# Reordering the last four Strassen–Winograd products of the SSM projection, and the post-processing that combines them

A Trainium2 kernel in Tile, reviewed for correctness before it was run.

## The reference

~~~python
import jax, jax.numpy as jnp
from jax import lax
import numpy as np
D_MODEL = 1024
BATCH = 1
SEQ = 1024
DEPTH = 1
SSM_HEADDIM = 64
SSM_HEADS = 16
SSM_INNER = SSM_HEADS * SSM_HEADDIM
SSM_GROUPS = 2
SSM_HPG = SSM_HEADS // SSM_GROUPS
SSM_STATE = 64
CONV_K = 4
CHUNK = 128
CONV_DIM = SSM_INNER + 2 * SSM_GROUPS * SSM_STATE
ATT_HEADS = 8
ATT_HEADDIM = 128
ATT_INNER = ATT_HEADS * ATT_HEADDIM
Q_BLOCK = 128
N_BRANCHES = 2
EPS = 1e-6
IN_SPLITS = (SSM_INNER, CONV_DIM, SSM_HEADS, ATT_INNER, ATT_INNER, ATT_INNER, ATT_INNER, ATT_HEADS, N_BRANCHES * D_MODEL)
IN_COLS = int(sum(IN_SPLITS))
kernel_name = "hybrid_ssd_fox_gated_block"
def _rmsnorm(x, w):
    xf = x.astype(jnp.float32)
    y = xf * lax.rsqrt(jnp.mean(xf * xf, axis=-1, keepdims=True) + EPS)
    return (y * w.astype(jnp.float32)).astype(x.dtype)
def _causal_depthwise_conv(u, w, b):
    ch = u.shape[-1]
    out = lax.conv_general_dilated(
        u, w[:, None, :].astype(u.dtype), window_strides=(1,), padding=[(CONV_K - 1, 0)],
        dimension_numbers=("NWC", "WIO", "NWC"), feature_group_count=ch)
    return out + b.astype(u.dtype)
def _ssd_branch(z, xbc, dt_raw, conv_w, conv_b, dt_bias, a_log, d_skip, ssm_norm_w):
    bsz, s, _ = xbc.shape
    g, r, p, n = SSM_GROUPS, SSM_HPG, SSM_HEADDIM, SSM_STATE
    nc = s // CHUNK
    xbc = jax.nn.silu(_causal_depthwise_conv(xbc, conv_w, conv_b))
    xs, bm, cm = jnp.split(xbc, [SSM_INNER, SSM_INNER + g * n], axis=-1)
    xs = xs.reshape(bsz, s, g, r, p)
    dt = jax.nn.softplus(dt_raw.astype(jnp.float32) + dt_bias.astype(jnp.float32)).reshape(bsz, s, g, r)
    a = dt * (-jnp.exp(a_log.astype(jnp.float32))).reshape(g, r)
    xdt = xs.astype(jnp.float32) * dt[..., None]
    xc = xdt.reshape(bsz, nc, CHUNK, g, r, p)
    bc = bm.astype(jnp.float32).reshape(bsz, nc, CHUNK, g, n)
    cc = cm.astype(jnp.float32).reshape(bsz, nc, CHUNK, g, n)
    ac = a.reshape(bsz, nc, CHUNK, g, r).transpose(0, 3, 4, 1, 2)
    a_cs = jnp.cumsum(ac, axis=-1)
    tril = jnp.tril(jnp.ones((CHUNK, CHUNK), dtype=bool))
    seg = a_cs[..., :, None] - a_cs[..., None, :]
    lmat = jnp.exp(jnp.where(tril, seg, -jnp.inf))
    cb = jnp.einsum("bclgn,bcsgn->bgcls", cc, bc)
    y_diag = jnp.einsum("bgrcls,bcsgrp->bclgrp", cb[:, :, None] * lmat, xc)
    decay_states = jnp.exp(a_cs[..., -1:] - a_cs)
    states = jnp.einsum("bclgn,bgrcl,bclgrp->bcgrpn", bc, decay_states, xc)
    states = jnp.concatenate([jnp.zeros_like(states[:, :1]), states], axis=1)
    cs = jnp.cumsum(jnp.pad(a_cs[..., -1], ((0, 0), (0, 0), (0, 0), (1, 0))), axis=-1)
    tril_c = jnp.tril(jnp.ones((nc + 1, nc + 1), dtype=bool))
    decay_chunk = jnp.exp(jnp.where(tril_c, cs[..., :, None] - cs[..., None, :], -jnp.inf))
    new_states = jnp.einsum("bgrzc,bcgrpn->bzgrpn", decay_chunk, states)
    prev_states = new_states[:, :-1]
    y_off = jnp.einsum("bclgn,bcgrpn,bgrcl->bclgrp", cc, prev_states, jnp.exp(a_cs))
    y = (y_diag + y_off).reshape(bsz, s, g, r, p) + d_skip.astype(jnp.float32).reshape(g, r)[..., None] * xs.astype(jnp.float32)
    y = y.reshape(bsz, s, SSM_INNER).astype(z.dtype)
    return _rmsnorm(y * jax.nn.silu(z), ssm_norm_w)
def _fox_branch(q, k, v, z, f_logit, b_f):
    bsz, s, _ = q.shape
    nb = s // Q_BLOCK
    q = q.reshape(bsz, s, ATT_HEADS, ATT_HEADDIM).transpose(0, 2, 1, 3)
    k = k.reshape(bsz, s, ATT_HEADS, ATT_HEADDIM).transpose(0, 2, 1, 3)
    v = v.reshape(bsz, s, ATT_HEADS, ATT_HEADDIM).transpose(0, 2, 1, 3)
    log_f = jax.nn.log_sigmoid(f_logit.astype(jnp.float32) + b_f.astype(jnp.float32))
    f_cum = jnp.cumsum(log_f, axis=1).transpose(0, 2, 1)
    scale = ATT_HEADDIM ** -0.5
    qb = q.reshape(bsz, ATT_HEADS, nb, Q_BLOCK, ATT_HEADDIM).transpose(2, 0, 1, 3, 4)
    fq = f_cum.reshape(bsz, ATT_HEADS, nb, Q_BLOCK).transpose(2, 0, 1, 3)
    qpos = jnp.arange(s, dtype=jnp.int32).reshape(nb, Q_BLOCK)
    kpos = jnp.arange(s, dtype=jnp.int32)
    def one_block(args):
        qi, fi, pi = args
        logits = jnp.einsum("bhqd,bhkd->bhqk", qi, k).astype(jnp.float32) * scale
        logits = logits + fi[..., :, None] - f_cum[..., None, :]
        logits = jnp.where(pi[:, None] >= kpos[None, :], logits, -jnp.inf)
        probs = jax.nn.softmax(logits, axis=-1).astype(v.dtype)
        return jnp.einsum("bhqk,bhkd->bhqd", probs, v)
    o = lax.map(one_block, (qb, fq, qpos))
    o = o.transpose(1, 0, 3, 2, 4).reshape(bsz, s, ATT_INNER)
    return o * jax.nn.silu(z)
def setup_inputs(seed: int = 0) -> dict:
    key = jax.random.key(seed)
    ks = jax.random.split(key, 20)
    d = D_MODEL
    x = jax.random.normal(ks[0], (BATCH, SEQ, d), jnp.float32)
    c = jax.random.normal(ks[1], (BATCH, d), jnp.float32)
    w_ada = jax.random.normal(ks[2], (d, 3 * d), jnp.float32) * d ** -0.5 * 0.5
    b_ada = jax.random.normal(ks[3], (3 * d,), jnp.float32) * 0.01
    norm_w = 1.0 + 0.05 * jax.random.normal(ks[4], (d,), jnp.float32)
    w_in = jax.random.normal(ks[5], (d, IN_COLS), jnp.float32) * d ** -0.5
    conv_w = jax.random.normal(ks[6], (CONV_K, CONV_DIM), jnp.float32) * 0.5
    conv_b = jax.random.normal(ks[7], (CONV_DIM,), jnp.float32) * 0.02
    dt0 = jnp.exp(jax.random.uniform(ks[8], (SSM_HEADS,), jnp.float32, np.log(1e-3), np.log(1e-1)))
    dt_bias = dt0 + jnp.log(-jnp.expm1(-dt0))
    a_log = jnp.log(jax.random.uniform(ks[9], (SSM_HEADS,), jnp.float32, 1.0, 16.0))
    d_skip = 1.0 + 0.1 * jax.random.normal(ks[10], (SSM_HEADS,), jnp.float32)
    ssm_norm_w = 1.0 + 0.05 * jax.random.normal(ks[11], (SSM_INNER,), jnp.float32)
    b_f = jnp.linspace(1.0, 6.0, ATT_HEADS, dtype=jnp.float32) + 0.1 * jax.random.normal(ks[12], (ATT_HEADS,), jnp.float32)
    b_gate = jax.random.normal(ks[13], (N_BRANCHES * d,), jnp.float32) * 0.01
    w_proj_ssm = jax.random.normal(ks[14], (SSM_INNER, d), jnp.float32) * SSM_INNER ** -0.5
    w_proj_att = jax.random.normal(ks[15], (ATT_INNER, d), jnp.float32) * ATT_INNER ** -0.5
    w_out = jax.random.normal(ks[16], (d, d), jnp.float32) * d ** -0.5
    final_norm_w = 1.0 + 0.05 * jax.random.normal(ks[17], (d,), jnp.float32)
    return {"x": x, "c": c, "w_ada": w_ada, "b_ada": b_ada, "norm_w": norm_w, "w_in": w_in,
            "conv_w": conv_w, "conv_b": conv_b, "dt_bias": dt_bias, "a_log": a_log, "d_skip": d_skip,
            "ssm_norm_w": ssm_norm_w, "b_f": b_f, "b_gate": b_gate, "w_proj_ssm": w_proj_ssm,
            "w_proj_att": w_proj_att, "w_out": w_out, "final_norm_w": final_norm_w}
def reference(x, c, w_ada, b_ada, norm_w, w_in, conv_w, conv_b, dt_bias, a_log, d_skip,
              ssm_norm_w, b_f, b_gate, w_proj_ssm, w_proj_att, w_out, final_norm_w):
    ada = jax.nn.silu(c) @ w_ada + b_ada
    shift, scale, gate = jnp.split(ada, 3, axis=-1)
    offsets = [int(o) for o in np.cumsum(IN_SPLITS)[:-1]]
    for _ in range(DEPTH):
        h = _rmsnorm(x, norm_w) * (1.0 + scale[:, None, :]) + shift[:, None, :]
        proj = jnp.einsum("bsd,de->bse", h, w_in)
        z_ssm, xbc, dt_raw, q, k, v, z_att, f_logit, g_logit = jnp.split(proj, offsets, axis=-1)
        y_ssm = _ssd_branch(z_ssm, xbc, dt_raw, conv_w, conv_b, dt_bias, a_log, d_skip, ssm_norm_w)
        y_att = _fox_branch(q, k, v, z_att, f_logit, b_f)
        g_ssm, g_att = jnp.split(jax.nn.sigmoid(g_logit + b_gate), N_BRANCHES, axis=-1)
        merged = g_ssm * jnp.einsum("bse,ed->bsd", y_ssm, w_proj_ssm) + g_att * jnp.einsum("bse,ed->bsd", y_att, w_proj_att)
        x = x + gate[:, None, :] * jnp.einsum("bsd,de->bse", merged, w_out)
    return _rmsnorm(x, final_norm_w)
_drawn_inputs = setup_inputs
def setup_inputs(seed=0):
    import zlib
    import numpy as np
    out = dict(_drawn_inputs(seed))
    spreads = {}
    factors = {'b_ada': 8.0,
     'norm_w': 4.486,
     'conv_b': 28.644,
     'd_skip': 200.0,
     'ssm_norm_w': 19.803,
     'b_gate': 32.01}
    for name, (base, spread) in spreads.items():
        noise = np.random.default_rng([zlib.crc32(name.encode()), seed]).standard_normal(out[name].shape)
        drawn = base * np.exp(spread * noise) if base else spread * noise
        out[name] = __import__('jax').numpy.asarray(drawn.astype(out[name].dtype))
    for name, factor in factors.items():
        out[name] = (out[name] * factor).astype(out[name].dtype)
    return out
~~~

## The kernel before

This version passed the check below.

Parts that the change does not touch are left out, as marked.

~~~python
from contextlib import ExitStack
import numpy as np
import concourse.bass as bass
import concourse.tile as tile
from concourse import mybir
from concourse.masks import make_identity
F32 = mybir.dt.float32
F32R = mybir.dt.float32r
AF = mybir.ActivationFunctionType
ALU = mybir.AluOpType
PSUM = bass.MemoryType.PSUM
DRAM = bass.MemoryType.DRAM
P = 128
S = 1024
D = 1024
NK = 8
NC = 8
SH = 16
AH = 8
EPS = 1e-6
QSCALE = 128 ** -0.5
BIG = 3.0e38
WU = 560
Z0, XB0, Q0, K0, ZA0, G0 = 0, 8, 18, 26, 34, 42
FIRST = (G0, G0 + 1, G0 + 2)
SPILL = (("q", 0), ("k", 0), ("k", 2), ("k", 4), ("q", 7), ("k", 5), ("k", 6), )
PSPILL = ()
SB = (3, 4, 3)
HCLOSE = 6
EARLY = {6: (1, 2), 7: (6,)}
ORDER = (1, 2, 6, 7, 5, 4, 3)
WPREP = {1: [('ps', 0)], 2: [('ps', 1)], 3: [('ps', 2)], 6: [('ps', 3), ('pa', 0)], 8: [('pa', 1)], 10: [('pa', 2), ('g', 0)], 12: [('pa', 3), ('g', 2), ('g', 3)], 11: [('g', 1)], 13: [('G', 0)], 15: [('o', 0)], 16: [('o', 1)], 17: [('o', 2)], 18: [('o', 3)]}
PREP = (6, 1, 0, 0, 0, 0, 0, 0, 1)
APRI, SPRI = 1000, 300
FILL = [[], [0, 2], [4, 5, 9], [1, 3, 6, 7, 8]]
PAIRS = [(G0 + 4, G0 + 5), (XB0 + 8, XB0 + 9), (G0 + 6, G0 + 7), (XB0, XB0 + 1), (Z0, Z0 + 1), (XB0 + 2, XB0 + 3),
# ... lines 37 to 41 left out
R_C, R_SHIFT, R_SCALE, R_NW, R_SNW, R_BG, R_CB, R_CW = 0, 8, 16, 24, 32, 40, 56, 66
NROWS = 106
def build(ctx, tc, t):
    nc = tc.nc
    V, A, G, PE, SP = nc.vector, nc.scalar, nc.gpsimd, nc.tensor, nc.sync
    const = ctx.enter_context(tc.tile_pool(name="const", bufs=1))
    wp = ctx.enter_context(tc.tile_pool(name="wp", bufs=1))
    evp = ctx.enter_context(tc.tile_pool(name="evp", bufs=1))
    dram = ctx.enter_context(tc.tile_pool(name="dram", bufs=1, space=DRAM))
    mmp = ctx.enter_context(tc.tile_pool(name="mmp", bufs=3, space=PSUM))
    def f32(ap):
        return ap.bitcast(F32)
    def ev(name):
        return evp.tile([P, 1028], F32, tag="ev", bufs=4, name=name)
# ... lines 56 to 59 left out
    def raw_tile():
        return wp.tile([P, WU], F32, tag="wr", bufs=4, name="wr")
    def hi_tile():
        return wp.tile([P, WU], F32R, tag="wh", bufs=5, name="wh")
    def lo_tile():
        return wp.tile([P, WU], F32R, tag="wl", bufs=5, name="wl")
# ... lines 66 to 69 left out
    def mm_tile():
        return mmp.tile([P, 512], F32, tag="mm", name="mm")
# ... lines 72 to 101 left out
    ident = const.tile([P, P], F32, name="ident")
    make_identity(nc, ident)
    ones = const.tile([P, P], F32, name="ones")
    V.memset(ones, 1.0)
    tri = const.tile([P, P], F32, name="tri")
    G.affine_select(out=tri, in_=ones, pattern=[[1, P]], channel_multiplier=-1, base=0,
                    compare_op=ALU.is_ge, fill=0.0)
    mhalf = const.tile([P, 8], F32, name="mhalf")
    V.memset(mhalf, -0.5)
    cols = const.tile([P, NROWS], F32, name="cols")
    hb = const.tile([P, 40], F32, name="hb")
    dskip = const.tile([P, 8], F32, name="dskip")
    f_scr = dram.tile([64, P], F32, name="f_scr")
    a_scr = dram.tile([P, P], F32, name="a_scr")
    e_scr = dram.tile([P, P], F32, name="e_scr")
    r_scr = dram.tile([8, P], F32, name="r_scr")
    o_scr = [dram.tile([P, S], F32, name=f"o_scr{h}") for h in range(AH)]
    g_scr = [dram.tile([P, S], F32, name=f"g_scr{j}") for j in range(16)]
    ws_scr = {(n, i, p): dram.tile([P, 512], F32, name=f"s{n}{i}_{p}")
              for n in ("ps", "pa", "o") for i in ((6, 7, 5, 3) if n != "o" else range(1, 8)) for p in range(4)}
    us_scr = [dram.tile([P, S], F32, name=f"us_scr{j}") for j in range(8)]
    m_scr = {}
    h_scr = [dram.tile([P, S], F32, name=f"h_scr{k}") for k in range(NK)]
    d_scr = dram.tile([P, 192], F32, name="d_scr")
    z_scr = [dram.tile([P, S], F32, name=f"z_scr{j}") for j in range(8)]
    za_scr = [dram.tile([P, S], F32, name=f"za_scr{j}") for j in range(8)]
    x_scr = [dram.tile([P, S], F32, name=f"x_scr{j}") for j in range(10)]
    u_scr = [dram.tile([P, S], F32, name=f"u_scr{j}") for j in range(8)]
    qk_scr = {(n, h): dram.tile([P, S], F32, name=f"{n}_scr{h}") for n, h in SPILL + PSPILL}
    v_scr = [[dram.tile([P, 4, 256], F32, name=f"v_scr{j}_{g}") for g in range(2)] for j in range(4)]
    hctx = ExitStack()
    hpool = hctx.enter_context(tc.tile_pool(name="hpool", bufs=1))
    hh = [hpool.tile([P, S], F32R, name=f"hh{k}") for k in range(NK)]
    hl = [hpool.tile([P, S], F32R, name=f"hl{k}") for k in range(NK)]
# ... lines 136 to 145 left out
    def w_in(n, i, p):
        if (n, i, p) in ws_scr:
            return unit(ws_scr[n, i, p], 512)
        return unit(t["w_" + n][p + 4 * (i == 4), i % 2 == 0 and 1 or 0], 512)
    with tc.tile_pool(name="st", bufs=1, side="right") as st, \
            tc.tile_pool(name="stp", bufs=1, space=PSUM) as stp:
        vrow = st.tile([NROWS, P], F32, name="vrow")
        SP.dma_start(out=vrow, in_=t["vecs"])
        xts, was, uraw = {}, {}, {}
        def load_x(*tbs):
            for tb in tbs:
                xts[tb] = st.tile([P, D], F32, tag="xt", bufs=8, name="xt")
                SP.dma_start(out=xts[tb], in_=t["x"][tb * P:(tb + 1) * P, :])
        def load_ada(g):
            was[g] = st.tile([P, 8, 256], F32, tag="wa", bufs=5, name="wa")
# ... lines 161 to 178 left out
        dsb = st.tile([P, 16], F32, name="dsb")
        SP.dma_start(out=dsb, in_=t["d_skip"].broadcast_to([P, 16]))
        vps = stp.tile([P, 512], F32, tag="tp", bufs=1, name="tp")
# ... lines 182 to 188 left out
        tc_ = st.tile([P, 8], F32, name="tc_")
# ... lines 190 to 195 left out
        ss = st.tile([P, 8], F32, name="ss")
        for tb in range(8):
# ... lines 198 to 200 left out
            rs = st.tile([P, 1], F32, tag="rs", bufs=8, name="rs")
# ... lines 202 to 204 left out
        av = st.tile([P, 8], F32, name="av")
        sv = st.tile([P, 8], F32, name="sv")
        ups = {}
        for i, (slab, hf) in enumerate([(slab, hf) for hf in range(2) for slab in FIRST]):
            ups[slab, hf] = mm_tile() if i < 3 else stp.tile([P, 512], F32, tag="um", bufs=3, name="um")
        uhl = {}
        for u in range(2):
            for slab in FIRST:
                if slab == FIRST[2]:
                    e = evp.tile([P, 1028], F32R, tag="ev", bufs=4, name="e2")
# ... lines 215 to 218 left out
        def ada_cols(k):
            cp = stp.tile([P, 512], F32, tag="cp", bufs=1, name="cp")
            acc = st.tile([P, 256], F32, tag="acc", bufs=2, name="acc")
# ... lines 222 to 234 left out
        def h_half(k, hf):
            fs = slice(hf * 512, (hf + 1) * 512)
            tp = stp.tile([P, 512], F32, tag="tp", bufs=1, name="tp")
# ... lines 238 to 240 left out
            xa = st.tile([P, 512], F32, tag="xa", bufs=4, name="xa")
# ... lines 242 to 263 left out
    dt = const.tile([P, NC, SH], F32, name="dt")
    acs = const.tile([P, NC, SH], F32, name="acs")
    dec = const.tile([P, NC, SH], F32, name="dec")
    ed = const.tile([P, NC, 8], F32, name="ed")
    fl = const.tile([P, P], F32, name="fl")
# ... lines 269 to 272 left out
    def v_slab(pair, dtf=None):
        vt = []
        def evac(tb, ps):
# ... lines 276 to 279 left out
            A.copy(out=vt[g][:, i:i + per, :], in_=ps[:, :, 0:256])
            if dtf is not None:
                V.tensor_copy(out=dtf[:, tb:tb + per, :], in_=ps[:, :, 256:280])
            if i + per == 4:
                SP.dma_start(out=v_scr[pair][g], in_=vt[g])
        if dtf is not None:
            with tc.issue_after(was["last"].ins):
                t_slab([t["w_v0"][u] for u in range(4)], 280, hh, hl, evac)
        else:
            t_slab([t["w_v"][pair - 1, u] for u in range(4)], 256, hh, hl, evac)
    with tc.tile_pool(name="pa", bufs=1, side="right") as pa, \
            tc.tile_pool(name="pap", bufs=1, space=PSUM) as pap:
# ... lines 292 to 318 left out
        def f_sums():
            ps = pap.tile([P, 512], F32, tag="pp", bufs=5, name="pp")
# ... lines 321 to 324 left out
        def ssm_sums():
# ... lines 326 to 331 left out
            ps = pap.tile([P, 512], F32, tag="pp", bufs=5, name="pp")
# ... lines 333 to 352 left out
        def pe_tile():
            return pa.tile([P, 512], F32, tag="pe", bufs=4, name="pe")
        def t_forms(k):
            th1, tl1, th2, tl2 = (pa.tile([P, S], F32R, name=f"t{n}{k}") for n in ("ha", "la", "hb", "lb"))
            b11, b12, b21, b22 = (pe_tile() if k % 2 == 0 else pa.tile([P, 512], F32, tag="sh", bufs=SB[1], name="sb")
# ... lines 358 to 371 left out
        def bank():
# ... lines 373 to 375 left out
            return pap.tile([P, 512], F32, tag="pp", bufs=5, name="pp")
        def c_pair(sa, sb, evac_a, evac_b):
# ... lines 378 to 381 left out
            def s_tile(tag, dtype, bufs):
                return pa.tile([P, 512], dtype, tag=tag, bufs=bufs, name=tag)
# ... lines 384 to 401 left out
            def prod(f, xs, k0, hf, ps=None):
                first, ps = ps is None, bank() if ps is None else ps
                hs = slice(hf * 512, (hf + 1) * 512)
                for k in range(4):
                    w = slice(k * P, (k + 1) * P)
                    xh, xl = xs[k0 + k]
                    PE.matmul(ps, lhsT=f[0][:, w], rhs=xh[:, hs], start=(first and k == 0), stop=False,
                              skip_group_check=True)
                    PE.matmul(ps, lhsT=f[0][:, w], rhs=xl[:, hs], start=False, stop=False, skip_group_check=True)
# ... lines 411 to 474 left out
        def w_sums(n, p, gb=None):
            def raw_in(sl, u):
                x = raw_tile()[:, :512]
                SP.dma_start(out=x, in_=t["w_" + n][sl, u])
                if gb is not None:
                    V.tensor_tensor(out=x, in0=x, in1=gb[:, 512 * (sl // 4):512 * (sl // 4) + 512],
                                                  op=ALU.mult)
                return x
            a11, a21, a22, a12 = raw_in(p, 0), raw_in(p + 4, 0), raw_in(p + 4, 1), raw_in(p, 1)
            s1, s2, s4 = (pa.tile([P, 512], F32, tag="sr", bufs=SB[0], name="sr") for _ in range(3))
# ... lines 485 to 488 left out
            outs = [(5, s1), (6, s2), (7, a21), (3, s4)]
            if gb is not None:
                outs += [(1, a11), (2, a12), (4, a22)]
            for i, x in outs:
# ... lines 493 to 511 left out
        for n, (sa, sb) in enumerate(PAIRS):
# ... lines 513 to 519 left out
            for wn, p in WPREP.get(n, ()):
                if wn == "g":
                    gb = out_gate(gb, p)
                elif wn == "G":
                    gb = gate_sum(gb)
                else:
# ... lines 526 to 530 left out
    with tc.tile_pool(name="sd", bufs=1, side="right") as sd, \
            tc.tile_pool(name="sdp", bufs=1, space=PSUM) as sdp:
        def sp():
            return sdp.tile([P, 512], F32, tag="sp", bufs=4, name="sp")
# ... lines 535 to 538 left out
        ch = [sd.tile([P, S], F32R, name=f"ch{g}") for g in range(2)]
        cl = [sd.tile([P, S], F32R, name=f"cl{g}") for g in range(2)]
        bs = [sd.tile([P, S], F32R, tag="m4", bufs=3, name="m4") for _ in range(2)]
# ... lines 542 to 550 left out
        cb = [sd.tile([P, NC, P], F32, name=f"cb{g}") for g in range(2)]
        bt = sd.tile([P, NC - 1, 2, P], F32R, name="bt")
# ... lines 553 to 566 left out
        def ssd_half(qd, hf, xs, ys, st32, sn):
            g = qd // 2
            gs = slice(g * 64, (g + 1) * 64)
            for c in range(4 * hf, 4 * hf + 4):
# ... lines 571 to 573 left out
                m4 = sd.tile([P, 2, 4, P], F32R, tag="m4", bufs=3, name="m4")
                ab = sd.tile([P, 4, P], F32, tag="ab", bufs=3, name="ab")
# ... lines 576 to 582 left out
                xps = sdp.tile([P, 512], F32, tag="xp", bufs=1, name="xp")
                for i in range(2):
                    PE.transpose(out=xps[:, i * P:(i + 1) * P], in_=xs[i][:, th], identity=ident)
                xr = sd.tile([P, 4, 256], F32R, tag="xr", bufs=2, name="xr")
# ... lines 587 to 590 left out
                xd = sd.tile([P, 256], F32, tag="xd", bufs=2, name="xd")
                V.tensor_tensor(out=h4(xd), in0=h4(xps[:, 0:256]), in1=hb4(dt), op=ALU.mult)
                if c < NC - 1:
                    xe = sd.tile([P, 256], F32, tag="xe", bufs=2, name="xe")
# ... lines 595 to 598 left out
                if c < NC - 1:
# ... lines 600 to 610 left out
                    sn = sd.tile([P, 256], F32R, tag="sn", bufs=2, name="sn")
# ... lines 612 to 619 left out
                if c > 0:
                    eb = sd.tile([P, 2, P], F32, tag="eb", bufs=2, name="eb")
# ... lines 622 to 643 left out
        sacc = sd.tile([P, S], F32, name="sacc")
        for qd in range(4):
            st32, sn = sd.tile([P, 256], F32, tag="st32", bufs=1, name="st32"), None
            for hf in range(2):
                hs = slice(hf * 512, (hf + 1) * 512)
                xs = [sd.tile([P, 512], F32, tag="xs", bufs=5, name="xs") for _ in range(2)]
                for i in range(2):
                    SP.dma_start(out=xs[i], in_=x_scr[2 * qd + i][:, hs])
                ys = sd.tile([P, 2, 512], F32, tag="ys", bufs=2, name="ys")
                with tc.high_priority(offset=SPRI):
                    sn = ssd_half(qd, hf, xs, ys, st32, sn)
                for i in range(2):
                    j = 2 * qd + i
                    zt = sd.tile([P, 512], F32, tag="zt", bufs=2, name="zt")
# ... lines 658 to 664 left out
                        A.activation(out=zt, in_=y, func=AF.Square)
                        V.tensor_tensor(out=sacc[:, hs], in0=sacc[:, hs], in1=zt, op=ALU.add)
                    SP.dma_start(out=u_scr[j][:, hs], in_=y)
            for f in FILL[qd]:
                fill[f]()
        rps = sp()
        for tb in range(8):
            PE.matmul(rps[:, 2 * tb:2 * tb + 1], lhsT=sacc[:, tb * P:(tb + 1) * P], rhs=ones[:, 0:1],
                      start=True, stop=True)
        rc = fl[:, 0:8]
        V.tensor_scalar(out=rc, in0=rps[:, 0:16].rearrange("p (a two) -> p a two", two=2)[:, :, 0],
                        scalar1=1.0 / 1024, scalar2=4 * EPS, op0=ALU.mult, op1=ALU.add)
        G.tensor_tensor(out=rc, in0=rc, in1=mhalf, op=ALU.pow)
        rtp = sp()
        PE.transpose(out=rtp[0:8, 0:P], in_=rc, identity=ident)
        rr = const.tile([8, P], F32, name="rr")
        V.tensor_copy(out=rr, in_=rtp[0:8, 0:P])
        SP.dma_start(out=r_scr, in_=rr)
    LO, HI = slice(0, 512), slice(512, 1024)
    rctx, finx = ExitStack(), ExitStack()
    m0p = rctx.enter_context(tc.tile_pool(name="m0p", bufs=1, side="right"))
    rb = m0p.tile([P, S], F32, tag="rb", bufs=1, name="rb")
    SP.dma_start(out=rb, in_=r_scr.rearrange("(o c) l -> o (c l)", o=1).broadcast_to([P, S]))
    def u_scaled(j):
        ut = ev("ut")
        SP.dma_start(out=ut[:, :S], in_=u_scr[j])
        V.scalar_tensor_tensor(out=ut[:, :S], in0=ut[:, :S], scalar=cols[:, R_SNW + j:R_SNW + j + 1], in1=rb,
                               op0=ALU.mult, op1=ALU.mult)
        SP.dma_start(out=us_scr[j], in_=ut[:, :S])
    banks = []
    def bank():
        banks.append(0)
        if not fpp or len(banks) % 8 in (1, 2, 3):
            return mm_tile()
        return fpp[0].tile([P, 512], F32, tag="pp", bufs=5, name="pp")
    fpp = []
    def fin_tile(tag, bufs, dtype=F32):
        return fin.tile([P, 512], dtype, tag=tag, bufs=bufs, name=tag)
    def tt_tile():
        return frp.tile([P, 512], F32, tag="tt", bufs=4, name="tt")
    def b_split(raw, eng=V):
        return split(raw, fin_tile("bh", 8, F32R), fin_tile("bl", 8, F32R), 512, eng)
    def b_form(i, b, early_t3=None):
        fs = []
        for k in range(4):
            b11, b12, b21, b22 = (b[q][k] if q in b else None for q in (11, 12, 21, 22))
            if i == 1:
                fs.append(b_split(b11))
            elif i == 2:
                fs.append(b_split(b21))
            elif i == 6:
                fs.append(b_t2(b11, b12, b22, b21))
            elif i == 7:
                t3 = tt_tile() if early_t3 is None else early_t3()
                V.tensor_tensor(out=t3, in0=b22, in1=b12, op=ALU.subtract)
                fs.append(b_split(t3))
            elif i == 5:
                fs.append(b_split(b11))
            elif i == 4:
                fs.append(b_split(b21))
            else:
                fs.append(b_split(b22))
        return fs
    def b_t2(b11, b12, b22, b21=None):
        t2 = tt_tile()
        V.tensor_tensor(out=b11, in0=b12, in1=b11, op=ALU.subtract)
        V.tensor_tensor(out=t2, in0=b22, in1=b11, op=ALU.subtract)
        f = b_split(t2)
        if b21 is not None:
            V.tensor_tensor(out=b21, in0=b21, in1=t2, op=ALU.subtract)
        return f
    RESULT = {2: (0, 0), 4: (1, 0), 3: (0, 1)}
    ONTO = {2: 1, 7: 6, 4: 6, 3: 5}
    def post(i, p, ps, x, held, done):
        if i == 1:
            x[p] = fin_tile("x1", 4)
            A.copy(out=x[p], in_=ps)
            held[1, p] = ps
        elif i == 6:
            V.tensor_tensor(out=ps, in0=ps, in1=x[p], op=ALU.add)
            A.copy(out=x[p], in_=ps)
            held[6, p] = ps
        elif i == 7:
            if (6, p) not in held:
                V.tensor_tensor(out=ps, in0=ps, in1=x[p], op=ALU.add)
                held[6, p] = ps
            held["u3", p] = fin_tile("u3", 4)
            A.copy(out=held["u3", p], in_=ps)
        elif i == 5:
            u3 = held.pop(("u3", p))
            V.tensor_tensor(out=u3, in0=ps, in1=u3, op=ALU.add)
            V.tensor_tensor(out=ps, in0=ps, in1=x[p], op=ALU.add)
            held[5, p] = ps
            done(1, 1, p, u3)
        else:
            done(*RESULT[i], p, ps)
    def prod_bank(i, p, held):
        ps = held.get((ONTO.get(i), p))
        return (bank(), True) if ps is None else (ps, False)
    def prod_c(i, n, bf, x, held, done, p=None):
        for p in range(4) if p is None else (p,):
            hi, lo = w_in(n, i, p)
            ps, new = prod_bank(i, p, held)
            for k in range(4):
                c = slice(k * P, (k + 1) * P)
                PE.matmul(ps, lhsT=hi[:, c], rhs=bf[k][0], start=(new and k == 0), stop=False, skip_group_check=True)
                PE.matmul(ps, lhsT=hi[:, c], rhs=bf[k][1], start=False, stop=False, skip_group_check=True)
                PE.matmul(ps, lhsT=lo[:, c], rhs=bf[k][0], start=False, stop=(k == 3), skip_group_check=True)
            post(i, p, ps, x, held, done)
    def loaded(tag, src):
        x = fin_tile(tag, 4) if tag in ("b12", "b22") else frp.tile([P, 512], F32, tag=tag, bufs=8, name=tag)
        SP.dma_start(out=x, in_=src)
        return x
    def b_quads(scr, qs):
        return {q: [loaded(f"b{q}", scr[k + 4 * (q > 20)][:, HI if q % 2 == 0 else LO]) for k in range(4)] for q in qs}
    def g_in(j, tk):
        gt = ev("gt")[:, :512]
        SP.dma_start(out=gt, in_=g_scr[j][:, HI if tk else LO])
        return gt
    sx, held = {}, {}
    def early(js):
        def piece(j, hs):
            e = raw_tile()[:, :512]
            SP.dma_start(out=e, in_=us_scr[j][:, hs])
            return e
        def form(i):
            fs = []
            for k in range(4):
                if i == 2:
                    e = piece(4 + k, LO)
                else:
                    e = piece(k, LO)
                    for q in {1: (), 6: (12, 22)}[i]:
                        V.tensor_tensor(out=e, in0=ub[q][k], in1=e, op=ALU.subtract)
                fs.append(b_split(e))
            return fs
        def done(ch, tk, p, ps):
            gt = g_in(p + 4 * ch, tk)
            V.scalar_tensor_tensor(out=gt, in0=gt, scalar=1.0, in1=ps, op0=ALU.add, op1=ALU.mult)
            m_scr[ch, tk, p] = dram.tile([P, 512], F32, name=f"m_scr{ch}{tk}{p}")
            SP.dma_start(out=m_scr[ch, tk, p], in_=gt)
        fs = {i: form(i) for i in js}
        if js == (6,):
            for p in range(4):
                hi, lo = w_in("ps", 6, p)
                ps = bank()
                for k in range(4):
                    c = slice(k * P, (k + 1) * P)
                    PE.matmul(ps, lhsT=hi[:, c], rhs=fs[6][k][0], start=(k == 0), stop=False)
                    PE.matmul(ps, lhsT=hi[:, c], rhs=fs[6][k][1], start=False, stop=False)
                    PE.matmul(ps, lhsT=lo[:, c], rhs=fs[6][k][0], start=False, stop=(k == 3))
                V.tensor_tensor(out=sx[p], in0=ps, in1=sx[p], op=ALU.add)
            return
        for p in range(4):
            mine = {}
            for i in js:
                prod_c(i, "ps", fs[i], sx, mine, done, p)
    with tc.tile_pool(name="at", bufs=1, side="right") as at, \
            tc.tile_pool(name="atp", bufs=1, space=PSUM) as atp:
        def qk_slab(h):
            qh, ql, kh, kl = (at.tile([P, S], F32R, tag=n, bufs=2, name=n) for n in ("qh", "ql", "kh", "kl"))
            def q_evac(hs, ps):
                A.activation(out=qh[:, hs], in_=ps, func=AF.Copy, scale=-QSCALE)
                V.scalar_tensor_tensor(out=ql[:, hs], in0=ps, scalar=-QSCALE, in1=f32(qh[:, hs]),
                                       op0=ALU.mult, op1=ALU.subtract)
            def k_evac(hs, ps):
                A.copy(out=kh[:, hs], in_=ps)
                V.tensor_tensor(out=kl[:, hs], in0=ps, in1=f32(kh[:, hs]), op=ALU.subtract)
            for n, slab, evac, hi, lo in (("q", Q0 + h, q_evac, qh, ql), ("k", K0 + h, k_evac, kh, kl)):
                if (n, h) in SPILL + PSPILL:
                    qt = ev("qt")
                    SP.dma_start(out=qt[:, :S], in_=qk_scr[n, h])
                    split(qt, hi, lo, S)
                else:
                    c_slab(t["w_c"], slab, hh, hl, evac)
            return qh, ql, kh, kl
        def z_load(h):
            zg = ev("zg")
            SP.dma_start(out=zg[:, :S], in_=za_scr[h])
            return zg
        def v_load(pair):
            vh, vl = [], []
            for g in range(2):
                vt = ev("vt")[:, :1024].rearrange("p (i c) -> p i c", i=4)
                SP.dma_start(out=vt, in_=v_scr[pair][g])
                vh.append(at.tile([P, 4, 256], F32R, tag="vh", bufs=3, name="vh"))
                vl.append(at.tile([P, 4, 256], F32R, tag="vl", bufs=3, name="vl"))
                split(vt, vh[g], vl[g], 4)
            return vh, vl
        def attend(h, q, vhl, zg):
            qh, ql, kh, kl = q
            vh, vl = vhl
            vs = slice((h % 2) * P, (h % 2 + 1) * P)
            fb = at.tile([P, S], F32, tag="fb", bufs=2, name="fb")
            SP.dma_start(out=fb, in_=f_scr[8 * h:8 * h + 8].rearrange("(o c) l -> o (c l)", o=1).broadcast_to([P, S]))
            for qq in (3, 2, 1, 0):
                prs = {}
                for b in (2 * qq + 1, 2 * qq):
                    n = (b + 1) * P
                    bs = slice(b * P, n)
                    G.affine_select(out=fb[:, bs], in_=fb[:, bs], pattern=[[-1, P]], channel_multiplier=1, base=0,
                                    compare_op=ALU.is_ge, fill=BIG)
                    pr = at.tile([P, S], F32, tag="pr", bufs=4, name="pr")
                    sm = at.tile([P, 2], F32, tag="sm", bufs=4, name="sm")
                    for n0 in range(0, n, 512):
                        n1 = min(n, n0 + 512)
                        lg = atp.tile([P, 512], F32, tag="lg", bufs=2, name="lg")
                        for i, (x, y) in enumerate(((qh, kh), (qh, kl), (ql, kh))):
                            PE.matmul(lg[:, :n1 - n0], lhsT=x[:, bs], rhs=y[:, n0:n1], start=(i == 0), stop=(i == 2))
                        V.tensor_tensor_reduce(out=pr[:, n0:n1], in0=lg[:, :n1 - n0], in1=fb[:, n0:n1], op0=ALU.add,
                                               op1=ALU.min, scale=1.0, scalar=BIG,
                                               accum_out=sm[:, n0 // 512:n0 // 512 + 1])
                    if n > 512:
                        V.tensor_tensor(out=sm[:, 0:1], in0=sm[:, 0:1], in1=sm[:, 1:2], op=ALU.min)
                    A.activation(out=pr[:, :n], in_=pr[:, :n], func=AF.Exp, scale=-1.0, bias=sm[:, 0:1],
                                 accum_out=sm[:, 1:2])
                    V.reciprocal(out=sm[:, 1:2], in_=sm[:, 1:2])
                    G.tensor_scalar(out=pr[:, :n], in0=pr[:, :n], scalar1=sm[:, 1:2], scalar2=0.5,
                                    op0=ALU.mult, op1=ALU.mult)
                    prs[b] = pr
                pv = atp.tile([P, 512], F32, tag="pv", bufs=1, name="pv")
                for jp in range(qq + 1):
                    last = jp == qq
                    w = 384 if last else 512
                    tp = atp.tile([P, 512], F32, tag="tp", bufs=2, name="tp")
                    blocks = [(2 * jp, 2 * qq, 0), (2 * jp, 2 * qq + 1, 128)]
                    blocks += [(2 * jp + 1, 2 * qq + 1, 256)] if last else [(2 * jp + 1, 2 * qq, 256),
                                                                           (2 * jp + 1, 2 * qq + 1, 384)]
                    for kb, b, o in blocks:
                        PE.transpose(out=tp[:, o:o + P], in_=prs[b][:, kb * P:(kb + 1) * P], identity=ident)
                    pth = at.tile([P, 512], F32R, tag="pth", bufs=2, name="pth")
                    ptl = at.tile([P, 512], F32R, tag="ptl", bufs=2, name="ptl")
                    A.copy(out=pth[:, :w], in_=tp[:, :w])
                    V.tensor_tensor(out=ptl[:, :w], in0=tp[:, :w], in1=f32(pth[:, :w]), op=ALU.subtract)
                    for kb in (2 * jp, 2 * jp + 1):
                        d = (kb % 2) * 256
                        o0 = 128 if (last and kb % 2) else 0
                        m = 256 - o0
                        for i, (x, y) in enumerate(((vh, pth), (vl, pth), (vh, ptl))):
                            PE.matmul(pv[:, o0:256], lhsT=x[kb // 4][:, kb % 4, vs], rhs=y[:, d:d + m],
                                      start=(kb == 0 and i == 0), stop=(kb == 2 * qq + 1 and i == 2))
                o = zg[:, qq * 256:(qq + 1) * 256]
                V.tensor_tensor(out=o, in0=pv[:, :256], in1=o, op=ALU.mult)
            SP.dma_start(out=o_scr[h], in_=zg[:, :S])
        prep = iter(range(8))
        for _ in range(PREP[-1]):
            u_scaled(next(prep))
        qkt = qk_slab(0)
        vv = v_load(0)
        for h in range(AH):
            if h == HCLOSE:
                hctx.close()
                fin = finx.enter_context(tc.tile_pool(name="fin", bufs=1))
            zg = z_load(h)
            with tc.high_priority(offset=APRI):
                attend(h, qkt, vv, zg)
            if h < AH - 1:
                if h % 2:
                    vv = v_load((h + 1) // 2)
                qkt = qk_slab(h + 1)
            if h in EARLY:
                early(EARLY[h])
                if 1 in EARLY[h]:
                    ub = b_quads(us_scr, (12, 22))
            for _ in range(PREP[h]):
                u_scaled(next(prep))
    frp = rctx.enter_context(tc.tile_pool(name="frp", bufs=1, side="right"))
    mq = {q: [frp.tile([P, 512], F32, tag="m", bufs=16, name="m") for _ in range(4)] for q in (11, 21, 22, 12)}
    with tc.tile_pool(name="finp", bufs=1, space=PSUM) as fpp_:
        fpp.append(fpp_)
        done_early = sum(EARLY.values(), ())
        b = {**ub, **b_quads(us_scr, (11, 21))}
        def ssm_done(ch, tk, p, ps):
            V.scalar_tensor_tensor(out=mq[11 + 10 * ch + tk][p], in0=g_in(p + 4 * ch, tk), scalar=1.0, in1=ps,
                                   op0=ALU.add, op1=ALU.mult)
        prep_u = True
        for i in ORDER:
            if i in done_early:
                continue
            if i in (5, 4) and prep_u:
                prep_u = False
                for p in range(4):
                    t2 = tt_tile()
                    V.tensor_tensor(out=b[11][p], in0=b[12][p], in1=b[11][p], op=ALU.subtract)
                    V.tensor_tensor(out=t2, in0=b[22][p], in1=b[11][p], op=ALU.subtract)
                    V.tensor_tensor(out=b[21][p], in0=b[21][p], in1=t2, op=ALU.subtract)
            prod_c(i, "ps", b_form(i, b, lambda: raw_tile()[:, :512]), sx, held, ssm_done)
        for ch, tk, p in m_scr:
            SP.dma_start(out=mq[11 + 10 * ch + tk][p], in_=m_scr[ch, tk, p])
        b = b_quads(o_scr, (11, 21, 12, 22))
        def att_done(ch, tk, p, ps):
            m = mq[11 + 10 * ch + tk][p]
            gt = g_in(8 + p + 4 * ch, tk)
            V.scalar_tensor_tensor(out=gt, in0=gt, scalar=1.0, in1=ps, op0=ALU.add, op1=ALU.mult)
            V.tensor_tensor(out=m, in0=m, in1=gt, op=ALU.add)
        held.clear()
        for i in ORDER:
            prod_c(i, "pa", b_form(i, b), sx, held, att_done)
        fw = frp.tile([P, S], F32, tag="fw", bufs=1, name="fw")
        SP.dma_start(out=fw, in_=t["final_norm_w"].broadcast_to([P, D]))
        rt = {}
        for tag, tk, hf in (("b11", 0, 0), ("b21", 1, 1), ("b12", 0, 1), ("b22", 1, 0)):
            for p in range(4):
                tb = 4 * tk + p
                rt[tb, hf] = loaded(tag, t["x"][tb * P:(tb + 1) * P, HI if hf else LO])
        qq = const.tile([P, 8, 2], F32, name="qq")
        def out_done(hf, tk, p, ps):
            tb = 4 * tk + p
            hs = HI if hf else LO
            last = (hf, tk) in ((1, 0), (0, 1))
            tm = ev("tm")
            ra, rz = rt[tb, hf], rt[tb, 1 - hf]
            V.tensor_tensor(out=ra, in0=ra, in1=ps, op=ALU.add)
            if not last:
                A.activation(out=tm[:, HI], in_=ra, func=AF.Square, accum_out=qq[:, tb, 0:1])
                V.tensor_scalar(out=qq[:, tb, 0:1], in0=qq[:, tb, 0:1], scalar1=1.0 / D, scalar2=EPS,
                                op0=ALU.mult, op1=ALU.add)
                V.tensor_tensor(out=ra, in0=ra, in1=fw[:, hs], op=ALU.mult)
                return
            A.activation(out=tm[:, HI], in_=ra, func=AF.Square, accum_out=qq[:, tb, 1:2])
            V.tensor_scalar(out=qq[:, tb, 1:2], in0=qq[:, tb, 1:2], scalar1=1.0 / D, scalar2=qq[:, tb, 0:1],
                            op0=ALU.mult, op1=ALU.add)
            G.tensor_tensor(out=qq[:, tb, 1:2], in0=qq[:, tb, 1:2], in1=mhalf[:, 0:1], op=ALU.pow)
            V.scalar_tensor_tensor(out=ra, in0=ra, scalar=qq[:, tb, 1:2], in1=fw[:, hs], op0=ALU.mult, op1=ALU.mult)
            A.activation(out=rz, in_=rz, func=AF.Copy, scale=qq[:, tb, 1:2])
            for h in range(2):
                SP.dma_start(out=t["out"][tb * P:(tb + 1) * P, HI if h else LO], in_=rt[tb, h])
        held.clear()
        for i in ORDER:
            bf = b_form(i, mq)
            ps = [prod_bank(i, tb, held) for tb in range(4)]
            def mms(k, tb, hi, lo):
                c = slice(tb * P, (tb + 1) * P)
                o, new = ps[tb]
                PE.matmul(o, lhsT=bf[k][0][:, c], rhs=hi[:, :512], start=(new and k == 0), stop=False,
                          skip_group_check=True)
                PE.matmul(o, lhsT=bf[k][0][:, c], rhs=lo[:, :512], start=False, stop=False, skip_group_check=True)
                PE.matmul(o, lhsT=bf[k][1][:, c], rhs=hi[:, :512], start=False, stop=(k == 3), skip_group_check=True)
            if i != ORDER[-1]:
                for k in range(4):
                    hi, lo = w_in("o", i, k)
                    for tb in range(4):
                        mms(k, tb, hi, lo)
                for tb in range(4):
                    post(i, tb, ps[tb][0], sx, held, out_done)
            else:
                fs = [w_in("o", i, k) for k in range(4)]
                for tb in range(4):
                    for k in range(4):
                        mms(k, tb, *fs[k])
                    post(i, tb, ps[tb][0], sx, held, out_done)
    rctx.close()
    finx.close()
def _c_units(w):
    n = w.shape[1] // 128
    return np.ascontiguousarray(w.reshape(2, 4, 128, n, 128).transpose(3, 0, 2, 1, 4)).reshape(n, 2, 128, 512)
def _ada_blocks(w):
    return np.ascontiguousarray(w.reshape(8, 128, 2, 8, 128).transpose(3, 1, 0, 2, 4)).reshape(8, 128, 8, 256)
def _t_units(w, c):
    n = w.shape[1] // c
    return np.ascontiguousarray(w.reshape(4, 2, 128, n, c).transpose(3, 0, 2, 1, 4)).reshape(n, 4, 128, 2 * c)
def _o_units(w):
    return np.ascontiguousarray(w.reshape(2, 4, 128, 2, 512).transpose(3, 1, 0, 2, 4)).reshape(8, 2, 128, 512)
def kernel(**inputs):
    import concourse.bacc as bacc
    from concourse.bass_utils import run_bass_kernel_spmd
    i = {k: np.asarray(v) for k, v in inputs.items()}
    w = i["w_in"]
    wz, wxbc, wdt = w[:, 0:1024], w[:, 1024:2304], w[:, 2304:2320]
    wq, wk, wv, wza = w[:, 2320:3344], w[:, 3344:4368], w[:, 4368:5392], w[:, 5392:6416]
    wf, wg = w[:, 6416:6424], w[:, 6424:8472]
# ... lines 1036 to 1055 left out
    t = {k: nc.dram_tensor(k, a.shape, mybir.dt.from_np(a.dtype), kind="ExternalInput").ap() for k, a in arrays.items()}
    t["out"] = nc.dram_tensor("out", (S, D), F32, kind="ExternalOutput").ap()
# ... lines 1058 to 1062 left out
~~~

## The change

The SSM output projection is computed as seven block products, of which 1, 2 and 6 already run under the attention phase. The change runs the remaining four as 7, 3, 5, 4. Product 3 needs only the raw `b22` quadrant, so the tensor engine has work while the vector engine builds the operand sums for 5 and 4. When product 3 comes before 5, its result is folded into the running sum `x[p]`, and product 5 then finishes both of its output quadrants at once. The attention and output projections keep the old order and the old accumulation of 3 onto the bank of 5.

~~~diff
--- before.py
+++ after.py
@@ -753,10 +753,16 @@
         elif i == 5:
             u3 = held.pop(("u3", p))
             V.tensor_tensor(out=u3, in0=ps, in1=u3, op=ALU.add)
             V.tensor_tensor(out=ps, in0=ps, in1=x[p], op=ALU.add)
-            held[5, p] = ps
             done(1, 1, p, u3)
+            if (3, p) in held:
+                done(*RESULT[3], p, ps)
+            else:
+                held[5, p] = ps
+        elif i == 3 and (5, p) not in held:
+            V.tensor_tensor(out=x[p], in0=ps, in1=x[p], op=ALU.add)
+            held[3, p] = None
         else:
             done(*RESULT[i], p, ps)
     def prod_bank(i, p, held):
         ps = held.get((ONTO.get(i), p))
@@ -931,17 +937,14 @@
     frp = rctx.enter_context(tc.tile_pool(name="frp", bufs=1, side="right"))
     mq = {q: [frp.tile([P, 512], F32, tag="m", bufs=16, name="m") for _ in range(4)] for q in (11, 21, 22, 12)}
     with tc.tile_pool(name="finp", bufs=1, space=PSUM) as fpp_:
         fpp.append(fpp_)
-        done_early = sum(EARLY.values(), ())
         b = {**ub, **b_quads(us_scr, (11, 21))}
         def ssm_done(ch, tk, p, ps):
             V.scalar_tensor_tensor(out=mq[11 + 10 * ch + tk][p], in0=g_in(p + 4 * ch, tk), scalar=1.0, in1=ps,
                                    op0=ALU.add, op1=ALU.mult)
         prep_u = True
-        for i in ORDER:
-            if i in done_early:
-                continue
+        for i in (7, 3, 5, 4):
             if i in (5, 4) and prep_u:
                 prep_u = False
                 for p in range(4):
                     t2 = tt_tile()
~~~

## The check

The check is the build for the chip, then a run in the instruction-level simulator with its race detector on. The run must end, and the outputs must be finite and agree with the reference within bounds. The ways it can end:

A. it passes
B. a data race: two accesses to the same memory (SBUF, PSUM or DRAM) that nothing orders, a PSUM bank conflict among them
C. a semaphore race: a wait that different increments can meet, or an increment or clear that is not ordered with a wait and can change what the wait sees
D. deadlock or hang: instructions wait on each other for ever, whether the build finds the cycle, the simulator stops, or the run times out
E. NaN or inf turns up in an output or on the way
F. wrong values: finite, but they differ from the reference by more than the check allows
G. a read of memory that was never written or still holds another tile's data, or an access out of bounds
H. the build refuses the kernel: no space, an operand or instruction that the hardware rules do not allow, or a check of the builder such as low-precision accumulation
I. the chip stops the program with an error

## The review, before the run

**Algebra.** After the early part, `sx[p]` holds U2.
- Product 7 makes U3 = P7 + U2 in its bank, stores it as `held[6, p]` and copies it to `u3`.
- Product 3 sets `x[p]` = U2 + P3.
- Product 5 gives u3 + P5 for (1,1) and P5 + U2 + P3 for (0,1).
- Product 4 accumulates onto U3 for (1,0).

These are the old sums in another order, so the values are right.

**Python state.**
- `held[3, p] = None` is never an `ONTO` target, and `held.clear()` removes it before the attention projection.
- With `ORDER`, product 5 finds no `(3, p)` and sets `held[5, p]`. Product 3 then takes the `else` branch as before.
- `x[p]` is replaced by a fresh tile at the next product 1.

**Operands.** Product 3 reads `b22`, which the prep loop only reads. Product 7 has read `b12` before prep. Both are safe.

**PSUM bits.** The U3 bank was opened by product 7 with `start=True`. The vector add does not change the written bits, so product 4 with `start=False` still accumulates.

**PSUM slots: the least trusted place.** Once `finp` is open, `bank()` picks the pool by count: `len(banks) % 8 in (1, 2, 3)` gives `mm` (3 slots), anything else gives `pp` (5 slots). `early((1, 2))` makes 4 calls, since 2 lands on the bank of 1. `early((6,))` makes 4 more, so the count starts at 8.

- Product 7 makes calls 9–12: mm, mm, mm, pp. All four stay alive as `held[6, p]` until product 4 has read them.
- Product 3 makes calls 13–16: four `pp`. One `pp` slot is held, so the other four fit. They are freed by the add into `x[p]`.
- Product 5 makes calls 17–20: mm, mm, mm, pp. All three `mm` slots still belong to product 7.

In the old order, product 5 took calls 13–16 (`pp`), and products 4 and 3 opened nothing. The alternation kept the held sets apart. The extra four banks for product 3 shift product 5 onto the set still in use.

**Can product 4 run ahead to free a bank?** Its matmuls can:
- `bh`/`bl` have 8 slots, enough for the forms of both 5 and 4.
- `wh`/`wl` have 5 slots: four for product 5 and one for product 4.
- Its operand does not depend on the results of product 5.

The bank is released only after the `scalar_tensor_tensor` in `ssm_done`, which also reads `g_in(...)`. That is an `ev` tile, and the tag has `bufs=4`.

In code order, product 5 asks for eight gate tiles, two per p: `done(1, 1, p, u3)` and then `done(*RESULT[3], p, ps)`. The first gate tile of product 4 is the ninth. Tiles of one tag are first written in code order. The gate tiles for p=0 and p=1 fill all four slots and are released only after product 5 has results for p=0 and p=1. Tile nine needs five earlier ones released.

The cycle is:
1. Product 5, p=0, waits for an `mm` slot.
2. Every `mm` slot waits for a `done` of product 4.
3. That `done` waits for an `ev` slot.
4. The `ev` slots wait for the `done` of product 5 at p=0 and p=1.
5. Those wait for the bank in step 1.

Product 5 at p=3 has a free `pp` bank, but its gate tiles are seventh and eighth, so it does not help. No other reader frees U3 early: the `u3` copy is separate, and product 4 still accumulates into the bank itself.

**Races and reads.** Dependencies are tracked per tile, and the change adds no untracked access. Shapes and dtypes are unchanged. The slot cycle should be found while the kernel is scheduled, before any simulation.

Chances: A 8%, B 1%, C 0.5%, D 86%, E 0.5%, F 2%, G 1%, H 0.5%, I 0.5%.

Forecast: D.

## The result

The version deadlocked.

~~~text
DeadlockException: Deadlock detected!
Tile gt_11468 (needed by I-11469, InstDMACopy from kernel.py::788) is waiting for a slot of tag 'ev' of pool 'evp' (bufs=4); all of that tag's slots are held by gt_11414, gt_11417, gt_11441, gt_11444.
Tile b12_12403 (needed by I-12404, InstDMACopy from kernel.py::782) is waiting for a slot of tag 'b12' (without tag= or offset=, a tile's tag is its name) of pool 'fin' (bufs=4); all of that tag's slots are held by b12_11621, b12_11623, b12_11625, b12_11627.
Tile b22_12411 (needed by I-12412, InstDMACopy from kernel.py::782) is waiting for a slot of tag 'b22' (without tag= or offset=, a tile's tag is its name) of pool 'fin' (bufs=4); all of that tag's slots are held by b22_11629, b22_11631, b22_11633, b22_11635.
Tile mm_11399 (needed by I-11400, InstMatmult from kernel.py::776) is waiting for a slot of tag 'mm' (without tag= or offset=, a tile's tag is its name) of pool 'mmp' (bufs=3); all of that tag's slots are held by mm_11183, mm_11205, mm_11227.
Tile bh_11737 (needed by I-11739, InstTensorCopy from kernel.py::67) is waiting for a slot of tag 'bh' (without tag= or offset=, a tile's tag is its name) of pool 'fin' (bufs=8); all of that tag's slots are held by bh_11377, bh_11381, bh_11385, bh_11389, bh_11637, bh_11641, bh_11645, bh_11649.
Tile x1_11693 (needed by I-11694, InstTensorCopy from kernel.py::741) is waiting for a slot of tag 'x1' (without tag= or offset=, a tile's tag is its name) of pool 'fin' (bufs=4); all of that tag's slots are held by x1_10541, x1_10585, x1_10629, x1_11672.
Tile pp_11722 (needed by I-11723, InstMatmult from kernel.py::776) is waiting for a slot of tag 'pp' (without tag= or offset=, a tile's tag is its name) of pool 'finp' (bufs=5); all of that tag's slots are held by pp_11249, pp_11480, pp_11659, pp_11680, pp_11701.
Tile tt_11957 (needed by I-11958, InstTensorTensor from kernel.py::719) is waiting for a slot of tag 'tt' (without tag= or offset=, a tile's tag is its name) of pool 'frp' (bufs=4); all of that tag's slots are held by tt_11841, tt_11849, tt_11857, tt_11865.
Tile wh_11777 (needed by I-11779, InstTensorCopy from kernel.py::67) is waiting for a slot of tag 'wh' (without tag= or offset=, a tile's tag is its name) of pool 'wp' (bufs=5); all of that tag's slots are held by wh_11395, wh_11422, wh_11449, wh_11718, wh_11755.
Tile wr_11894 (needed by I-11895, InstDMACopy from kernel.py::58) is waiting for a 
  line 1061, in kernel: with tile.TileContext(nc, schedule_with_timeline_sim=True) as tc, ExitStack() as ctx:
~~~

## The repair

A later version passed the same check. Against the failing version:

~~~diff
--- before.py
+++ after.py
@@ -937,19 +937,19 @@
     frp = rctx.enter_context(tc.tile_pool(name="frp", bufs=1, side="right"))
     mq = {q: [frp.tile([P, 512], F32, tag="m", bufs=16, name="m") for _ in range(4)] for q in (11, 21, 22, 12)}
     with tc.tile_pool(name="finp", bufs=1, space=PSUM) as fpp_:
         fpp.append(fpp_)
         b = {**ub, **b_quads(us_scr, (11, 21))}
         def ssm_done(ch, tk, p, ps):
             V.scalar_tensor_tensor(out=mq[11 + 10 * ch + tk][p], in0=g_in(p + 4 * ch, tk), scalar=1.0, in1=ps,
                                    op0=ALU.add, op1=ALU.mult)
         prep_u = True
-        for i in (7, 3, 5, 4):
+        for i in (7, 3, 4, 5):
             if i in (5, 4) and prep_u:
                 prep_u = False
                 for p in range(4):
                     t2 = tt_tile()
                     V.tensor_tensor(out=b[11][p], in0=b[12][p], in1=b[11][p], op=ALU.subtract)
                     V.tensor_tensor(out=t2, in0=b[22][p], in1=b[11][p], op=ALU.subtract)
                     V.tensor_tensor(out=b[21][p], in0=b[21][p], in1=t2, op=ALU.subtract)
             prod_c(i, "ps", b_form(i, b, lambda: raw_tile()[:, :512]), sx, held, ssm_done)
         for ch, tk, p in m_scr:
~~~

## Why

**Banks.** Once `finp` is open, `bank()` chooses by call count: `len(banks) % 8 in (1, 2, 3)` takes one of the three `mm` slots, anything else one of the five `pp` slots. The early products make eight calls, four for product 1 (product 2 lands on its banks) and four for product 6.

- Product 7 makes calls 9 to 12: `mm`, `mm`, `mm`, `pp`. They stay alive as `held[6, p]` until product 4, which accumulates on them, has been read by `ssm_done`.
- Product 3 now runs before 5, so it opens calls 13 to 16, all `pp`. The add into `x[p]` frees them.
- Product 5 makes calls 17 to 20, so its first three want the `mm` slots that product 7 still holds.

Before the change, product 5 made calls 13 to 16, all `pp`, and products 4 and 3 opened none.

**Gates.** Each `done` loads a gate tile of tag `ev`, which has four slots. In the new order product 5 calls `done` twice per p, so it has eight gate tiles in code before the first of product 4. The gate DMA needs no matmul result, so the tiles for p=0 and p=1 fill the tag at once.

**The message.** Numbers can be counted from `mm_11399`:

- Its twelve matmuls are 11400 to 11411, and the two vector adds are 11412 and 11413.
- The gate tiles are then 11414 and 11417, each followed by its DMA and its `scalar_tensor_tensor`.
- The next trip is 27 later, giving 11441 and 11444, then 11468. These are the four holders and the waiter of tag `ev`.
- So `mm_11399` is product 5 at p=0. Its holders `mm_11183`, `mm_11205`, `mm_11227`, spaced 22 apart, fit product 7 at p=0, 1, 2.

In code order the holder of `mm` is product 7, the waiter is product 5, and the reader that frees product 7's banks is product 4, after both. Product 4's matmuls seem to have run: the `bh` holders are product 5's group and a later one, with none between. Its `done` cannot run, since its gate tiles queue behind `gt_11468`. The cycle:

1. Product 5 at p=0 waits for a bank of product 7.
2. That bank waits for product 4's `done`.
3. That `done` waits for an `ev` slot.
4. The `ev` slots wait for product 5 at p=0 and p=1.

Product 5 at p=3 got `pp_11480`, and its own gates (by the same count 11495 and 11498) come after `gt_11468`, so it releases no `ev` slot and no bank of product 7. The other waiters, such as `pp_11722` and `x1_11693`, are in the attention projection or later (`b12_12403` and `b22_12411` are loads of `x` for the output projection) and queue behind this.

**The repair.** Only one line changes: `for i in (7, 3, 4, 5):`. Product 4 opens no bank, and its four gate tiles now come first in code order. Its `done` calls release product 7's banks before product 5 asks for calls 17 to 20. The call counts and both pools are unchanged. This cures the cycle: the last reader of the held banks now stands before the code that wants their slots. The prep step still comes before both products, as its test is `i in (5, 4)`. The new branches of `post` are kept unchanged.

**Not settled.** By arithmetic, seven `ev` slots would also let product 4's first gate tile in: six stay held, and the seventh passes through p=3. That, or sending product 5 to other banks, is not run. The message is cut off within the `wr` line.

## On a chip

The fault stops the build, so no program reaches the chip and no wrong result could come from it. This rests on the tool's message, raised inside the tile context; nothing shown says what a chip would do with such a schedule.

## The review in hindsight

The review named the cause and chose the right letter. The deciding step was to number the `bank()` calls: "The extra four banks for product 3 shift product 5 onto the set still in use."

It did not stop there, because a clash over `mm` alone need not deadlock: product 4 could run ahead and free the banks. It checked that escape against `bh`, `wh` and the operands, then found it shut by "The first gate tile of product 4 is the ninth" against `bufs=4`. The message bears this out: the four holders of `ev` are the gate tiles of product 5 at p=0 and p=1, and the `bh` holders suggest that product 4's matmuls did run ahead.

One looseness: "Those wait for the bank in step 1" is exact only for p=0. Product 5 at p=1 waits for the second `mm` slot, which is held in the same way.

## What to carry to other kernels

When products that share PSUM slots by a running call count are reordered, number the calls again: one product that newly opens banks can move later ones to another pool. For each bank that is held for a later accumulation, place its last reader in code order against the next request for its slot. If that reader stands later, check every tag it needs, since tiles of one tag are first written in code order and prefetched loads can fill the tag before it.
